# A change to a kernel

A Trainium2 kernel in raw Bass. Each change is traced through the code before it is run; then its result is given, and at the end why.

## The inputs

From the reference program:

~~~python
D_MODEL = 1024
BATCH = 1
SEQ = 256
DEPTH = 2
N_HEADS = 16
HEAD_DIM = D_MODEL // N_HEADS
ROPE_DIM = HEAD_DIM // 4
ROPE_THETA = 500000.0
NSA_KV_HEADS = 4
NSA_GROUP = N_HEADS // NSA_KV_HEADS
CMP_BLOCK = 32
CMP_STRIDE = 16
CMP_HIDDEN = 256
SEL_BLOCK = 64
SEL_TOPK = 16
WINDOW = 512
NSA_Q_CHUNK = 128
NSA_Q_DIM = N_HEADS * HEAD_DIM
NSA_KV_DIM = NSA_KV_HEADS * HEAD_DIM
NSA_IN = NSA_Q_DIM + 6 * NSA_KV_DIM + 3 * N_HEADS
MOBA_BLOCK = 256
MOBA_TOPK = 3
MOBA_Q_CHUNK = 64
D_FF = -(-8 * D_MODEL // (3 * 256)) * 256
ALPHA = (2 * DEPTH) ** 0.25
BETA = (8 * DEPTH) ** -0.25
N_NSA = (DEPTH + 1) // 2
N_MOBA = DEPTH // 2
LN_EPS = 1e-5
LARGE = 1e30
kernel_name = 'hybrid_nsa_moba_deepnorm'
~~~

The reference program's inputs, by name, type and shape:

~~~text
x: float32 [1, 256, 1024]
positions: int32 [1, 256]
nsa_w_in: float32 [1, 1024, 2608]
nsa_w_o: float32 [1, 1024, 1024]
nsa_ck_pos: float32 [1, 32, 64]
nsa_ck_w1: float32 [1, 2048, 256]
nsa_ck_w2: float32 [1, 256, 64]
nsa_cv_pos: float32 [1, 32, 64]
nsa_cv_w1: float32 [1, 2048, 256]
nsa_cv_w2: float32 [1, 256, 64]
moba_w_in: float32 [1, 1024, 3072]
moba_w_o: float32 [1, 1024, 1024]
ffn_wg: float32 [2, 1024, 2816]
ffn_wu: float32 [2, 1024, 2816]
ffn_wd: float32 [2, 2816, 1024]
ln1_g: float32 [2, 1024]
ln1_b: float32 [2, 1024]
ln2_g: float32 [2, 1024]
ln2_b: float32 [2, 1024]
~~~

## The kernel

This version passes the check below. Parts that the changes do not touch are left out, as marked.

~~~python
import math
from contextlib import ExitStack
import numpy as np
import concourse.bass as bass
from concourse import mybir
S = 256
D = 1024
HD = 64
NH = 16
KV = 4
HALF = 2
P = 128
KT = D // P
FF = 2816
FC = 256
NFC = FF // FC
CB = 32
CS = 16
NCMP = (S - CB) // CS + 1
HID = 256
ROPE = HD // 4
THETA = 500000.0
ALPHA = (2 * 2) ** 0.25
EPS = 1e-5
SCALE = HD ** -0.5
NEG = -1e30
UNIT = 2048
RAW = 3
SLOTS = 4
NSA_CHUNKS = 5
MOBA_CHUNKS = 6
U_NSA = 0
U_WO0 = U_NSA + 2 * NSA_CHUNKS
U_FF0 = U_WO0 + 4
U_MOBA = U_FF0 + 3 * NFC
U_WO1 = U_MOBA + 2 * MOBA_CHUNKS
U_FF1 = U_WO1 + 4
UNITS = U_FF1 + 3 * NFC
NSA_JOBS = 16
MOBA_JOBS = 8
JOBS = NSA_JOBS + MOBA_JOBS
def build(nc, x_rows, x_cols, stream, w_gates, w1, w2, cpos, positions, norms, out):
# ... lines 43 to 46 left out
    ALU = mybir.AluOpType
    ACT = mybir.ActivationFunctionType
    AX = mybir.AxisListType
    with ExitStack() as ctx:
        def sb(name, shape, dt=f32):
            return ctx.enter_context(nc.sbuf_tensor(name, shape, dt))
        def sem(name):
            return ctx.enter_context(nc.semaphore(name))
        raw = sb("raw", [P, RAW, UNIT])
        w_hi = sb("w_hi", [P, SLOTS, UNIT], f32r)
        w_lo = sb("w_lo", [P, SLOTS, UNIT], f32r)
        x = sb("x", [P, HALF, D])
        a_hi = sb("a_hi", [P, HALF, KT, P], f32r)
        a_lo = sb("a_lo", [P, HALF, KT, P], f32r)
# ... lines 61 to 69 left out
        h_rows = arena[:, 6656:7168].rearrange("p (h n) -> p h n", h=HALF)
# ... lines 71 to 76 left out
        h_hi = sb("h_hi", [P, HALF, 2, P], f32r)
        h_lo = sb("h_lo", [P, HALF, 2, P], f32r)
# ... lines 79 to 96 left out
        sums = sb("sums", [P, JOBS, HALF, 2])
# ... lines 98 to 106 left out
        ident = sb("ident", [P, P])
# ... lines 108 to 121 left out
        ps = ctx.enter_context(nc.psum_tensor("ps", [P, 8, 512], f32))
        raw_in = [sem(f"raw_in{s}") for s in range(RAW)]
        hi_ready = sem("hi_ready")
        lo_ready = sem("lo_ready")
        w_used = sem("w_used")
# ... lines 127 to 177 left out
        first_sums = sem("first_sums")
        first_silu = sem("first_silu")
        first_h = sem("first_h")
        last_sums = sem("last_sums")
        last_silu = sem("last_silu")
        last_h = sem("last_h")
        last_hT = sem("last_hT")
        last_hi_ready = sem("last_hi_ready")
        last_lo_ready = sem("last_lo_ready")
        h_ready = sem("h_ready")
        hT_done = sem("hT_done")
        h_hi_ready = sem("h_hi_ready")
        h_lo_ready = sem("h_lo_ready")
        sums_done = sem("sums_done")
        var_ready = sem("var_ready")
        rstd_ready = sem("rstd_ready")
        x_ready = sem("x_ready")
        centred = sem("centred")
        first_half_scaled = sem("first_half_scaled")
        first_half_out = sem("first_half_out")
        xT_done = sem("xT_done")
        v_step = sem("v_step")
        g_step = sem("g_step")
        stored = sem("stored")
        block = ctx.enter_context(nc.Block())
        SMALL = 6
        A_X, A_O0, A_N0, A_N1, A_O1 = 4, 12, 16, 20, 28
        KC, Q0, Q1, KS, MQ0, MQ1, MK0, MK1 = range(8)
        X_QUARTERS = ((0, 0), (1, 0), (0, 1), (1, 1))
        def nsa_job(i):
            t, branch = i // 2, i % 2
            s = branch * KV + t // 2
            return t, s, (64 * s, 64 * s), branch == 0, branch == 1
        def moba_job(i):
            return i, i, (128 * i, 128 * i + 64), True, True
        FIRST_ODD_JOB = 4
        NSA = dict(jobs=NSA_JOBS, job=nsa_job, j0=0, a0=A_X, u=U_WO0)
        MOBA = dict(jobs=MOBA_JOBS, job=moba_job, j0=NSA_JOBS, a0=A_N1, u=U_WO1)
        MOBA_BANKS = [0, 2, 0, 2, 6, 6]
        CHUNK_BANKS = ((3, 1), (0, 3))
        AT_ONCE = 4
        TURN_UNITS = 3 * AT_ONCE
        SUM_BANK = [(2, 3, 0, 1), (4, 5, 6, 7)] * 2
        TURN_BANK = [(4, 5, 6, 7), (0, 1, 4, 5)] * 2
        PIECES = (((0, 1), (1, 2), (2, 3), (3, 4)), ((0, 2), (2, 4)), ((0, 2), (2, 4)))
        OPEN_BEFORE = (0, 3, 4)
        OPEN_PIECES = 5
        WARM_UP = 25
        OUT_PIECES = ((0, 0, 512), (0, 512, 1024), (1, 0, 512), (1, 512, 768), (1, 768, 1024))
        def open_piece(u, n):
            return OPEN_BEFORE[u] + n
        def last_piece(u, n):
            return n == len(PIECES[u]) - 1
        acc_flat = ps[:, :, :].rearrange("p b n -> p (b n)")
        pT_ps = ps[:, 4:6, 0:384].rearrange("p q (n r) -> p n q r", r=HD)
        def x_quarter(of, q):
            half, part = X_QUARTERS[q]
            return of[:, half, 512 * part:512 * (part + 1)]
        a_hi_flat = a_hi[:, :, :, :].rearrange("p h k r -> p h (k r)")
        a_lo_flat = a_lo[:, :, :, :].rearrange("p h k r -> p h (k r)")
        set_ps = ps[:, 4:6, :].rearrange("p b (t r) -> p (b t) r", r=S)
        hT_ps = ps[:, 2, :].rearrange("p (h t r) -> p h t r", h=HALF, t=2)
        def last_hT_ps(half):
            return ps[:, 2 + half, 0:FC].rearrange("p (t r) -> p t r", t=2)
        def s_bank(b, h):
            return 2 * (1 - b) + h
        def out_ps(t):
            return ps[:, 6 + t % 2, 0:S].rearrange("p (h r) -> p h r", h=HALF)
        def set_target(k, lo, hi):
            if k in (Q0, Q1, MQ0, MQ1):
                i = k - MQ0 if k >= MQ0 else k - Q0
                return qT[lo:hi, 4 * i:4 * i + 4, :]
            i = k - MK0
            return kk[lo:hi, 4 * i:4 * i + 4, :]
        @block.sync
        def _(sp):
            def load_x(q):
                sp.dma_start(x_quarter(x_cols_raw, q), x_quarter(x_cols, q)).then_inc(xT_in[q], 16)
            def load_piece(u, n):
                k0, k1 = PIECES[u][n]
                at = slice(512 * k0, 512 * k1)
                landed = raw_in[u] if last_piece(u, n) else piece_in[open_piece(u, n)]
                sp.dma_start(raw[:, u, at], stream[u, :, at]).then_inc(landed, 16)
# ... lines 261 to 276 left out
            with sp.Fori(1, UNITS // RAW) as t:
                for s in range(RAW):
                    sp.wait_ge(lo_ready, (t - 1) * RAW + s + 1)
                    unit = stream[bass.ds(t * RAW + s, 1), :, :].rearrange("a p n -> (a p) n")
                    sp.dma_start(raw[:, s, :], unit).then_inc(raw_in[s], 16)
            for n, (half, lo, hi) in enumerate(OUT_PIECES):
                if half == 0:
# ... lines 284 to 291 left out
            def link(ins):
                steps[0] += 1
                ins.then_inc(g_step, 1)
                gp.wait_ge(g_step, steps[0])
# ... lines 296 to 342 left out
            def load_gain(l):
                gp.dma_start(gain[:, 0, :], norms[l, 0:1, :].to_broadcast([P, D])).then_inc(gain_in, 16)
                gp.dma_start(gain[:, 1, :], norms[l, 1:2, :].to_broadcast([P, D])).then_inc(gain_in, 16)
            def finish_first_half():
                for n, (of, lo, hi) in enumerate(OUT_PIECES[0:2]):
                    gp.wait_ge(first_half_scaled, n + 1)
                    nc.gpsimd.tensor_tensor(x[:, 0, lo:hi], x[:, 0, lo:hi], gain[:, 1, lo:hi], ALU.add).then_inc(first_half_out, 1)
            def roots(l):
                for half in range(HALF):
                    gp.wait_ge(var_ready, 2 * l + half + 1)
                    nc.gpsimd.tensor_tensor(rstd[:, l, half:half + 1], var_eps[:, l, half:half + 1],
                                            minus_half[:, :], ALU.pow).then_inc(rstd_ready, 1)
                    if l == 3 and half == 0:
                        finish_first_half()
            def rows_done(sets):
                gp.wait_ge(turned, sets)
# ... lines 359 to 371 left out
        def _(act):
            units = [0]
            def copy(dst, src, scale=1.0):
                return nc.scalar.activation(dst, src, ACT.Copy, scale=scale)
            def round_unit(u, later=0):
                act.wait_ge(raw_in[u % RAW], 16 * TURN_UNITS // RAW * later + 16 * (u // RAW + 1))
                if u >= SLOTS:
                    act.wait_ge(w_used, TURN_UNITS * later + (u - SLOTS + 1))
                copy(w_hi[:, u % SLOTS, :], raw[:, u % RAW, :]).then_inc(hi_ready, 1)
            def round_half_unit(u, part):
                at = slice(1024 * part, 1024 * (part + 1))
                if part == 0:
                    act.wait_ge(raw_in[u % RAW], 16 * (u // RAW + 1))
                    act.wait_ge(w_used, u - SLOTS + 1)
                copy(w_hi[:, u % SLOTS, at], raw[:, u % RAW, at]).then_inc(piece_hi if part == 0 else hi_ready, 1)
                if part == 1:
                    units[0] = u + 1
            def round_to(end):
                for u in range(units[0], end):
                    round_unit(u)
                units[0] = max(units[0], end)
            def copy_set(k):
                act.wait_ge(turned, k + 1)
                copy(set_target(k, 0, HD), set_ps[0:HD]).then_inc(set_a, 1)
            def copy_keys():
                act.wait_ge(turned, KS + 1)
                copy(kk[0:HD, 0:8:2, :], set_ps[0:HD])
                copy(kk[HD:P, 0:8:2, :], set_ps[0:HD]).then_inc(set_a, 1)
# ... lines 400 to 404 left out
            def x_hi(q):
                act.wait_ge(xT_in[q], 16)
                copy(x_quarter(a_hi_flat, q), x_quarter(x_cols_raw, q)).then_inc(a_hi_ready, 1)
            def part_hi(u, n):
                k0, k1 = PIECES[u][n]
                at = slice(512 * k0, 512 * k1)
                if last_piece(u, n):
                    act.wait_ge(raw_in[u], 16)
                else:
                    act.wait_ge(piece_in[open_piece(u, n)], 16)
                copy(w_hi[:, u, at], raw[:, u, at]).then_inc(hi_ready if last_piece(u, n) else piece_hi, 1)
            x_hi(0)
            for n in range(4):
# ... lines 418 to 429 left out
            def load_w1(piece):
                at = slice(CS // 2 * (piece % 2), CS // 2 * (piece % 2 + 1))
                act.dma_start(w1_sb[:, piece // 2, at], w1[:, piece // 2, at]).then_inc(w1_in, 16)
            load_w1(0)
            act.wait_ge(small_in, 16 * SMALL)
            copy(wg_hi[:, :, :], wg_raw[:, :, :]).then_inc(wg_hi_ready, 1)
            load_w1(1)
            act.wait_ge(w_used, 2)
            copy(rows[:, 0, :, :], ps[:, 0:2, :]).then_inc(evac, 1)
            round_to(5)
            load_w1(2)
            load_w1(3)
            act.wait_ge(w_used, 4)
            copy(rows[:, 1, :, :], ps[:, 2:4, :], SCALE).then_inc(evac, 1)
            round_to(6)
            act.wait_ge(gatesT_done, 1)
            act.wait_ge(consts, 1)
            copy(hid_rows[0:96, :], ps[0:96, 0, 0:S]).then_inc(gatesT_ready, 1)
            round_to(8)
            copy_set(Q0)
# ... lines 450 to 453 left out
            round_to(9)
            act.wait_ge(w_used, 6)
            copy(rows[:, 0, :, :], ps[:, 0:2, :], SCALE).then_inc(evac, 1)
            round_to(10)
            act.wait_ge(hid_done, 1)
# ... lines 459 to 467 left out
            round_to(11)
            act.wait_ge(w_used, 8)
            copy(rows[:, 1, :, :], ps[:, 2:4, :]).then_inc(evac, 1)
            act.wait_ge(s_cmp_ready, 1)
            nc.scalar.activation(e_cmp[:, :, :, :], e_cmp[:, :, :, :], ACT.Exp).then_inc(e_cmp_ready, 1)
            copy_keys()
            round_to(U_WO0 + 2)
            act.wait_ge(e_cmpT_done, 1)
            copy(e_cmpT, ps[:, 1, :].rearrange("p (b h r) -> p b h r", b=2, h=HALF)).then_inc(e_cmpT_ready, 1)
            act.dma_start(x[:, :, :], x_rows).then_inc(x_in, 16)
            def attend(jobs, job, j0, a0, u, evacuate_values):
# ... lines 479 to 492 left out
                def outputs_hi(i):
                    act.wait_ge(pv_done, j0 + i + 1)
                    t = job(i)[0]
                    copy(a_hi[:, :, t, :], out_ps(t)).then_inc(a_hi_ready, 1)
                exp(0)
                if j0 == 0:
# ... lines 499 to 502 left out
                for i in range(jobs):
# ... lines 504 to 508 left out
                    if i >= 2:
                        act.wait_ge(pv_done, j0 + i - 1)
                    copy(probsT[:, i % 2, :].rearrange("p (n q r) -> p n q r", q=2, r=HD), pT_ps).then_inc(pT_ready, 1)
                    if i + 2 < jobs:
                        exp(i + 2)
                for i in range(jobs - 2, jobs):
                    if job(i)[4]:
                        outputs_hi(i)
            def norm_hi(l, u):
                round_to(u + 2 if l % 2 == 0 else u + 3)
                for half in range(HALF):
                    for part in range(2):
                        act.wait_ge(xT_done, 4 * l + 2 * half + part + 1)
                        copy(a_hi[:, half, 4 * part:4 * part + 4, :],
                             ps[:, TURN_BANK[l][2 * half + part], :].rearrange("p (k r) -> p k r", k=4)
                             ).then_inc(a_hi_ready, 1)
                    if half == 0:
                        round_to(u + 4)
            def ffn(u0, c0):
                def silu_of(c, whole):
                    act.wait_ge(w_used, whole)
                    nc.scalar.activation(silu[:, :, :], ps[:, 0:2, 0:FC], ACT.Silu).then_inc(silu_ready, 1)
                def silu_half(half, bank):
                    return nc.scalar.activation(silu[:, half, :], ps[:, bank, 0:FC], ACT.Silu)
                def hidden_hi(c):
                    act.wait_ge(hT_done, c0 + c + 1)
                    copy(h_hi[:, :, :, :], hT_ps).then_inc(h_hi_ready, 1)
                act.wait_ge(first_sums, u0 // U_FF1 + 1)
                silu_half(0, CHUNK_BANKS[0][0]).then_inc(first_silu, 1)
                act.wait_ge(w_used, u0 + 2)
                silu_half(1, CHUNK_BANKS[0][1]).then_inc(silu_ready, 1)
                round_to(u0 + 5)
                hidden_hi(0)
                round_to(u0 + 6)
                act.wait_ge(w_used, u0 + 4)
                silu_half(0, CHUNK_BANKS[1][0])
                silu_half(1, CHUNK_BANKS[1][1]).then_inc(silu_ready, 1)
                round_to(u0 + 8)
                hidden_hi(1)
                round_to(u0 + 9)
                with act.Fori(0, (NFC - 3) // AT_ONCE) as t:
                    for j in range(AT_ONCE):
                        c, at = AT_ONCE * t + (2 + j), u0 + 3 * (2 + j)
                        round_unit(at + 3, t)
                        silu_of(c, TURN_UNITS * t + (at + 1))
                        round_unit(at + 4, t)
                        hidden_hi(c)
                        round_unit(at + 5, t)
# ... lines 557 to 560 left out
                silu_half(0, 0).then_inc(last_silu, 1)
                act.wait_ge(w_used, u0 + 3 * c + 1)
                silu_half(1, 1).then_inc(silu_ready, 1)
                act.wait_ge(last_hT, u0 // U_FF1 + 1)
                copy(last_hi[:, 0, :, :], last_hT_ps(0)).then_inc(last_hi_ready, 1)
                if u0 < U_FF1:
                    round_half_unit(u0 + 3 * c + 4, 0)
                act.wait_ge(hT_done, c0 + c + 1)
                copy(last_hi[:, 1, :, :], last_hT_ps(1)).then_inc(h_hi_ready, 1)
                if u0 < U_FF1:
                    round_half_unit(u0 + 3 * c + 4, 1)
            def nsa_values(half):
                if half == 0:
                    act.wait_ge(first_values, 1)
                else:
                    act.wait_ge(w_used, U_WO0)
                last = copy(values[:, half, 0:512], ps[:, 6 + half, :])
                if half == 1:
                    last.then_inc(evac, 1)
            def moba_values(n):
                act.wait_ge(w_used, U_MOBA + 2 * (4 + n) + 2)
                copy(values[:, :, 512 * n:512 * (n + 1)], ps[:, 6:8, :]).then_inc(evac, 1)
            attend(**NSA, evacuate_values=nsa_values)
            norm_hi(0, U_FF0)
            ffn(U_FF0, 0)
            norm_hi(1, U_MOBA)
            for n in range(MOBA_CHUNKS - 1):
                if 2 <= n:
                    copy_set(MQ0 + n - 2)
                round_to(min(U_MOBA + 2 * n + 5, U_WO1))
                act.wait_ge(w_used, U_MOBA + 2 * n + 2)
                b = n % 2
                if n in (2, 3):
                    act.wait_ge(turned, MQ0 + n - 1)
                if n < 4:
                    copy(rows[:, b, :, :], ps[:, 2 * b:2 * b + 2, :], SCALE if n < 2 else 1.0).then_inc(evac, 1)
                else:
                    moba_values(0)
# ... lines 599 to 609 left out
        def _(dve):
            steps = [0]
            units = [0]
            def link(ins):
                steps[0] += 1
                ins.then_inc(v_step, 1)
                dve.wait_ge(v_step, steps[0])
            def step(ins):
                steps[0] += 1
                ins.then_inc(v_step, 1)
                return steps[0]
            def minus(dst, a, b):
                return nc.vector.tensor_tensor(dst, a, b, ALU.subtract)
            def rest_of_unit(u, later=0):
                dve.wait_ge(hi_ready, TURN_UNITS * later + (u + 1))
                minus(w_lo[:, u % SLOTS, :], raw[:, u % RAW, :], w_hi[:, u % SLOTS, :].bitcast(f32)).then_inc(lo_ready, 1)
            def rest_of_half_unit(u, part, done):
                at = slice(1024 * part, 1024 * (part + 1))
                if part == 0:
                    dve.wait_ge(piece_hi, OPEN_PIECES + done)
                else:
                    dve.wait_ge(hi_ready, u + 1)
                ins = minus(w_lo[:, u % SLOTS, at], raw[:, u % RAW, at], w_hi[:, u % SLOTS, at].bitcast(f32))
                if part == 1:
                    ins.then_inc(lo_ready, 1)
                    units[0] = u + 1
            def rest_to(end):
                for u in range(units[0], end):
                    rest_of_unit(u)
                units[0] = max(units[0], end)
            def rotate(b, chunks, count, heads):
                dve.wait_ge(evac, chunks)
                r = rows[:, b, :, 0:heads * HD].rearrange("p h (n d) -> p h n d", d=HD)
                t, u = turn[:, 0, :, 0:heads, :], turn[:, 1, :, 0:heads, :]
                def wide(table, lo, hi):
                    return table[:, :, lo:hi].unsqueeze(2).to_broadcast([P, HALF, heads, hi - lo])
                nc.vector.tensor_tensor(t, r[:, :, :, 0:16], wide(cos2, 0, 16), ALU.mult)
                nc.vector.tensor_tensor(u[:, :, :, 0:8], r[:, :, :, 8:16], wide(sin2, 0, 8), ALU.mult)
                link(nc.vector.tensor_tensor(u[:, :, :, 8:16], r[:, :, :, 0:8], wide(sin2, 8, 16), ALU.mult))
                nc.vector.tensor_tensor(r[:, :, :, 0:16], t, u, ALU.add).then_inc(roped, 1)
                dve.wait_ge(roped, count)
            def copy_set(k):
                dve.wait_ge(turned, k + 1)
                nc.vector.tensor_copy(set_target(k, HD, P), set_ps[HD:P]).then_inc(set_v, 1)
            def copy_keys():
                dve.wait_ge(turned, KS + 1)
                nc.vector.tensor_copy(kk[0:HD, 1:8:2, :], set_ps[HD:P])
                nc.vector.tensor_copy(kk[HD:P, 1:8:2, :], set_ps[HD:P]).then_inc(set_v, 1)
            def x_lo(q):
                dve.wait_ge(a_hi_ready, q + 1)
                minus(x_quarter(a_lo_flat, q), x_quarter(x_cols_raw, q),
                      x_quarter(a_hi_flat, q).bitcast(f32)).then_inc(a_lo_ready, 1)
            def part_lo(u, n):
                k0, k1 = PIECES[u][n]
                at = slice(512 * k0, 512 * k1)
                if last_piece(u, n):
                    dve.wait_ge(hi_ready, u + 1)
                else:
                    dve.wait_ge(piece_hi, open_piece(u, n) + 1)
                minus(w_lo[:, u, at], raw[:, u, at],
                      w_hi[:, u, at].bitcast(f32)).then_inc(lo_ready if last_piece(u, n) else piece_lo, 1)
# ... lines 671 to 689 left out
            ROUND = 1.5 * 2.0 ** 23
# ... lines 691 to 698 left out
            LIMIT = 3.1415925
# ... lines 700 to 766 left out
            def attend(jobs, job, j0, a0, u):
                def row_maxima(i):
                    b = i % 2
                    dve.wait_ge(s_ready, j0 + i + 1)
                    for half in range(HALF):
                        keys = P * (half + 1)
                        last = nc.vector.tensor_reduce(
                            neg_max[:, j0 + i, half, :],
                            ps[:, s_bank(b, 0):s_bank(b, 1) + 1, P * half:P * half + keys], AX.X, ALU.max, negate=True)
                    last.then_inc(max_ready, 1)
# ... lines 777 to 792 left out
                def outputs_lo(i):
                    t = job(i)[0]
                    dve.wait_ge(a_hi_ready, a0 + t + 1)
                    minus(a_lo[:, :, t, :], out_ps(t), a_hi[:, :, t, :].bitcast(f32)).then_inc(a_lo_ready, 1)
                row_maxima(0)
                if j0 == 0:
# ... lines 799 to 816 left out
            def norm(l, u, a0):
                def quarter_sums(half, part):
                    if half == 1 and (part == 1 or l % 2 == 0):
                        dve.wait_ge(w_used, u - 1 + part)
                    else:
                        dve.wait_ge(sums_done, 5 * (l // 2) + 2 * (l % 2) + 2 * half + part + 1)
                def add_residual(half, part):
                    at = slice(512 * part, 512 * (part + 1))
                    quarter_sums(half, part)
                    return step(nc.vector.scalar_tensor_tensor(x[:, half, at], x[:, half, at], ALPHA,
                                                               ps[:, SUM_BANK[l][2 * half + part], :], ALU.mult, ALU.add))
                def quarter_statistics(half, part):
                    dve.wait_ge(v_step, add_residual(half, part))
                    return step(nc.vector.bn_stats(bn[:, part, :], x[:, half, 512 * part:512 * (part + 1)]))
                def last_quarter_statistics(half):
                    dve.wait_ge(v_step, quarter_statistics(half, 1))
                    aggregated = step(nc.vector.bn_aggr(mean_var[:, l, half, :], bn[:, :, :].rearrange("p a b -> p (a b)")))
                    dve.wait_ge(v_step, aggregated)
                    nc.vector.tensor_scalar(var_eps[:, l, half:half + 1], mean_var[:, l, half, 1:2],
                                            EPS, None, ALU.add).then_inc(var_ready, 1)
# ... lines 837 to 855 left out
                def columns_lo(half, part):
                    dve.wait_ge(a_hi_ready, a0 + 2 * half + part + 1)
                    minus(a_lo[:, half, 4 * part:4 * part + 4, :],
                          ps[:, TURN_BANK[l][2 * half + part], :].rearrange("p (k r) -> p k r", k=4),
                          a_hi[:, half, 4 * part:4 * part + 4, :].bitcast(f32)).then_inc(a_lo_ready, 1)
                dve.wait_ge(gain_in, 32 * (l + 1))
                if l == 0:
# ... lines 863 to 865 left out
                finish(0)
                if l < 3:
                    rest_to(u + 1)
                    columns_lo(0, 0)
                    columns_lo(0, 1)
                quarter_statistics(1, 0)
                if l < 3:
                    rest_to(u + 2)
                last_quarter_statistics(1)
                finish(1)
                if l < 3:
                    rest_to(u + 3)
                    columns_lo(1, 0)
                    columns_lo(1, 1)
            def ffn(u0, c0):
                def hidden(c):
                    dve.wait_ge(silu_ready, c0 + c + 1)
                    nc.vector.tensor_tensor(h_rows[:, :, :], silu[:, :, :], ps[:, 0:2, FC:2 * FC],
                                            ALU.mult).then_inc(h_ready, 1)
                def hidden_lo(c):
                    dve.wait_ge(h_hi_ready, c0 + c + 1)
                    minus(h_lo[:, :, :, :], hT_ps, h_hi[:, :, :, :].bitcast(f32)).then_inc(h_lo_ready, 1)
                def last_lo_half(half):
                    return minus(last_lo[:, half, :, :], last_hT_ps(half), last_hi[:, half, :, :].bitcast(f32))
                def hidden_half(half, bank):
                    return nc.vector.tensor_tensor(h_rows[:, half, :], silu[:, half, :], ps[:, bank, FC:2 * FC], ALU.mult)
                dve.wait_ge(first_silu, u0 // U_FF1 + 1)
                hidden_half(0, CHUNK_BANKS[0][0]).then_inc(first_h, 1)
                dve.wait_ge(silu_ready, c0 + 1)
                hidden_half(1, CHUNK_BANKS[0][1]).then_inc(h_ready, 1)
                rest_to(u0 + 5)
                hidden_lo(0)
                rest_to(u0 + 6)
                dve.wait_ge(silu_ready, c0 + 2)
                hidden_half(0, CHUNK_BANKS[1][0])
                hidden_half(1, CHUNK_BANKS[1][1]).then_inc(h_ready, 1)
                rest_to(u0 + 8)
                hidden_lo(1)
                rest_to(u0 + 9)
                with dve.Fori(0, (NFC - 3) // AT_ONCE) as t:
                    for j in range(AT_ONCE):
                        c, at = AT_ONCE * t + (2 + j), u0 + 3 * (2 + j)
                        rest_of_unit(at + 3, t)
# ... lines 909 to 916 left out
                hidden_half(0, 0).then_inc(last_h, 1)
                dve.wait_ge(silu_ready, c0 + c + 1)
                hidden_half(1, 1).then_inc(h_ready, 1)
                dve.wait_ge(last_hi_ready, u0 // U_FF1 + 1)
                last_lo_half(0).then_inc(last_lo_ready, 1)
                if u0 < U_FF1:
                    rest_of_half_unit(u0 + 3 * c + 4, 0, 1)
                dve.wait_ge(h_hi_ready, c0 + c + 1)
                last_lo_half(1).then_inc(h_lo_ready, 1)
                if u0 < U_FF1:
                    rest_of_half_unit(u0 + 3 * c + 4, 1, 1)
# ... lines 928 to 946 left out
        def _(pe):
            def product(dst, hi, lo, m_hi, m_lo, start, stop):
                nc.tensor.matmul(dst, hi, m_hi, start=start, stop=False)
                nc.tensor.matmul(dst, hi, m_lo, start=False, stop=False)
                return nc.tensor.matmul(dst, lo, m_hi, start=False, stop=stop)
            def rows_by_weights(u, unit, half, bank, tiles=range(4)):
                s = u % SLOTS
                for k in tiles:
                    at = slice(512 * k, 512 * (k + 1))
                    kt = 4 * unit + k
                    last = product(ps[:, bank, :], a_hi[:, half, kt, :], a_lo[:, half, kt, :],
                                   w_hi[:, s, at], w_lo[:, s, at], start=kt == 0, stop=kt == KT - 1)
                return last
            def one_unit(u, unit, banks, halves=(0, 1), count=None):
                pe.wait_ge(lo_ready, (u if count is None else count) + unit + 1)
                for half in halves:
                    last = rows_by_weights(u + unit, unit, half, banks[half])
                if 1 in halves:
                    last.then_inc(w_used, 1)
            def chunk(u, banks, count=None):
                for unit in range(2):
                    one_unit(u, unit, banks, count=count)
            def turn_x(l, half):
                for part in range(2):
                    pe.wait_ge(x_ready, 4 * l + 2 * half + part + 1)
                    for k in range(4 * part, 4 * part + 4):
                        at = 512 * TURN_BANK[l][2 * half] + P * k
                        last = nc.tensor.transpose(acc_flat[:, at:at + P], x[:, half, P * k:P * (k + 1)], ident[:, :])
                    last.then_inc(xT_done, 1)
            def high_products(u, bank, tiles):
                for k in tiles:
                    at = slice(512 * k, 512 * (k + 1))
                    for rows_of in (a_hi, a_lo):
                        nc.tensor.matmul(ps[:, bank, :], rows_of[:, 0, k, :], w_hi[:, u % SLOTS, at],
                                         start=k == 0 and rows_of is a_hi, stop=False)
            def low_products(u, bank):
                for k in range(4):
                    nc.tensor.matmul(ps[:, bank, :], a_hi[:, 0, k, :], w_lo[:, u % SLOTS, 512 * k:512 * (k + 1)],
                                     start=False, stop=False)
            def first_chunk(u, ready, l, banks, next_bank):
                for half in range(HALF):
                    for unit in range(2):
                        pe.wait_ge(a_lo_ready, ready + 2 * half + unit + 1)
                        pe.wait_ge(lo_ready, u + unit + 1)
                        last = rows_by_weights(u + unit, unit, half, banks[half])
                        if half == 1:
                            last.then_inc(w_used, 1)
                    if half == 0:
                        if l % 2 == 0:
                            last.then_inc(first_sums, 1)
                            pe.wait_ge(var_ready, 2 * l + 2)
                        pe.wait_ge(hi_ready, u + 3)
                        high_products(u + 2, next_bank, range(2))
                        turn_x(l, 1)
                        high_products(u + 2, next_bank, range(2, 4))
                        pe.wait_ge(lo_ready, u + 3)
                        low_products(u + 2, next_bank)
            def set_free(k):
                if k > Q0:
                    pe.wait_ge(set_a, k - Q0)
                pe.wait_ge(set_v, k)
            def turn_rows(k, b):
                for t in range(4):
                    for half in range(HALF):
                        last = nc.tensor.transpose(set_ps[:, t, P * half:P * (half + 1)],
                                                   rows[:, b, half, P * t:P * (t + 1)], ident[:, :])
                last.then_inc(turned, 1)
# ... lines 1014 to 1017 left out
            def one_product(rows_of, weights_of, u, k, half, start=False, stop=False):
                kt = 4 * u + k
                return nc.tensor.matmul(ps[:, half, :], rows_of[:, half, kt, :], weights_of[:, u, 512 * k:512 * (k + 1)],
                                        start=start, stop=stop)
# ... lines 1022 to 1041 left out
            def second_rows(u):
                pe.wait_ge(a_hi_ready, 2 * u + 2)
                for k in range(4):
                    one_product(a_hi, w_hi, u, k, 1, start=u == 0 and k == 0)
                    one_product(a_hi, w_lo, u, k, 1)
                pe.wait_ge(a_lo_ready, 2 * u + 2)
                for k in range(4):
                    last = one_product(a_lo, w_hi, u, k, 1, stop=u == 1 and k == 3)
                last.then_inc(w_used, 1)
# ... lines 1051 to 1151 left out
            def turn_probs(i_all):
                b = i_all % 2
                pe.wait_ge(p_scaled, i_all + 1)
                if i_all > 0:
                    pe.wait_ge(pT_ready, i_all)
                blocks_of = [256 * half + h * P * (half + 1) for h in range(2) for half in range(HALF)]
                blocks_of += [256 + h * S + P for h in range(2)]
                for n, at in enumerate(blocks_of):
                    for part in range(2):
                        of = slice(HD * part, HD * (part + 1))
                        last = nc.tensor.transpose(pT_ps[:, n, part, :], probs[of, b, at:at + P], ident[of, of])
                last.then_inc(pT_done, 1)
# ... lines 1164 to 1180 left out
            def attend(jobs, job, j0, a0, u):
                for i in range(jobs):
                    if i + 2 < jobs:
                        scores(job, j0, i + 2)
                    else:
                        c = i - (jobs - 2)
                        if c == 0:
                            pe.wait_ge(a_lo_ready, a0 + 3)
                            pe.wait_ge(p_ready, j0 + jobs - 1)
                        pe.wait_ge(lo_ready, u + c + 1)
                        rows_by_weights(u + c, 0, 0, SUM_BANK[0][c], tiles=range(3))
                        pe.wait_ge(a_lo_ready, a0 + 4)
                        rows_by_weights(u + c, 0, 0, SUM_BANK[0][c], tiles=range(3, 4))
                    turn_probs(j0 + i)
                    if i == 1:
                        pe.wait_ge(evac, NSA_CHUNKS + (MOBA_CHUNKS if j0 > 0 else 0))
                        if j0 == 0:
                            pe.wait_ge(e_cmpT_ready, 1)
# ... lines 1199 to 1201 left out
            def output_weights(u, a0, l):
                for unit in range(2, 4):
                    pe.wait_ge(lo_ready, u + unit + 1)
                    pe.wait_ge(a_lo_ready, a0 + 7)
                    rows_by_weights(u + unit, 1, 0, SUM_BANK[l][unit - 2], tiles=range(3))
                    pe.wait_ge(a_lo_ready, a0 + 8)
                    rows_by_weights(u + unit, 1, 0, SUM_BANK[l][unit - 2], tiles=range(3, 4)).then_inc(sums_done, 1)
                for unit in range(4):
                    if unit == 2:
                        turn_x(l, 0)
                    rows_by_weights(u + unit, unit // 2, 1, SUM_BANK[l][2 + unit % 2]).then_inc(w_used, 1)
            def ffn(u0, c0, ready, l):
                def down_part(s, half, k, hi, lo, start, stop, c):
                    at = slice(1024 * k + 512 * c, 1024 * k + 512 * (c + 1))
                    return product(ps[:, 4 + 2 * half + c, :], hi[:, half, k, :], lo[:, half, k, :],
                                   w_hi[:, s, at], w_lo[:, s, at], start=start, stop=stop)
                def down(s, start):
                    for half in range(HALF):
                        for k in range(2):
                            for c in range(2):
                                last = down_part(s, half, k, h_hi, h_lo, start and k == 0, False, c)
                    last.then_inc(w_used, 1)
                def turn_hidden(c):
                    pe.wait_ge(h_ready, c0 + c + 1)
                    for half in range(HALF):
                        for t in range(2):
                            last = nc.tensor.transpose(hT_ps[:, half, t, :], h_rows[:, half, P * t:P * (t + 1)], ident[:, :])
                    last.then_inc(hT_done, 1)
                def turn_last_hidden(half):
                    for t in range(2):
                        last = nc.tensor.transpose(last_hT_ps(half)[:, t, :], h_rows[:, half, P * t:P * (t + 1)], ident[:, :])
                    return last
                def step(c, at, later):
                    chunk(at - 1, (0, 1), count=later + (at - 1))
                    pe.wait_ge(h_lo_ready, c0 + c)
                    pe.wait_ge(lo_ready, later + (at + 2))
                    down((at + 1) % SLOTS, False)
                    turn_hidden(c)
                first_chunk(u0, ready, l, CHUNK_BANKS[0], CHUNK_BANKS[1][0])
                pe.wait_ge(first_h, u0 // U_FF1 + 1)
                rows_by_weights(u0 + 2, 0, 1, CHUNK_BANKS[1][1]).then_inc(w_used, 1)
                turn_hidden(0)
                pe.wait_ge(lo_ready, u0 + 4)
                for half in range(HALF):
                    last = rows_by_weights(u0 + 3, 1, half, CHUNK_BANKS[1][half])
                last.then_inc(w_used, 1)
                pe.wait_ge(h_lo_ready, c0 + 1)
                pe.wait_ge(lo_ready, u0 + 5)
                down((u0 + 4) % SLOTS, True)
                turn_hidden(1)
                with pe.Fori(0, (NFC - 3) // AT_ONCE) as t:
                    for j in range(AT_ONCE):
                        step(AT_ONCE * t + (2 + j), u0 + 3 * (2 + j), TURN_UNITS * t)
                c = NFC - 1
                s_before, s_last = (u0 + 3 * c + 1) % SLOTS, (u0 + 3 * c + 2) % SLOTS
                one_unit(u0 + 3 * c - 1, 0, (0, 1))
                pe.wait_ge(lo_ready, u0 + 3 * c + 1)
                rows_by_weights(u0 + 3 * c, 1, 0, 0).then_inc(last_sums, 1)
                rows_by_weights(u0 + 3 * c, 1, 1, 1).then_inc(w_used, 1)
                pe.wait_ge(last_h, u0 // U_FF1 + 1)
                turn_last_hidden(0).then_inc(last_hT, 1)
                pe.wait_ge(h_lo_ready, c0 + c)
                pe.wait_ge(lo_ready, u0 + 3 * c + 2)
                for cols in range(2):
                    down_part(s_before, 0, 0, h_hi, h_lo, False, False, cols)
                pe.wait_ge(h_ready, c0 + c + 1)
                turn_last_hidden(1).then_inc(hT_done, 1)
                for cols in range(2):
                    down_part(s_before, 0, 1, h_hi, h_lo, False, False, cols)
                pe.wait_ge(last_lo_ready, u0 // U_FF1 + 1)
                pe.wait_ge(lo_ready, u0 + 3 * NFC)
                for cols in range(2):
                    for k in range(2):
                        last = down_part(s_last, 0, k, last_hi, last_lo, False, k == 1, cols)
                    last.then_inc(sums_done, 1)
                for k in range(2):
                    for cols in range(2):
                        last = down_part(s_before, 1, k, h_hi, h_lo, False, False, cols)
                last.then_inc(w_used, 1)
                pe.wait_ge(h_lo_ready, c0 + NFC)
                for cols in range(2):
                    if cols == 1 and l + 1 < 3:
                        turn_x(l + 1, 0)
                    for k in range(2):
                        last = down_part(s_last, 1, k, last_hi, last_lo, False, k == 1, cols)
                    last.then_inc(sums_done if cols == 0 else w_used, 1)
            pe.wait_ge(lo_ready, 10)
            rows_by_weights(9, 1, 0, 6).then_inc(first_values, 1)
            pe.wait_ge(set_a, KS)
# ... lines 1291 to 1300 left out
            scores(nsa_job, 0, 1)
            rows_by_weights(9, 1, 1, 7, tiles=range(2, 4)).then_inc(w_used, 1)
            attend(**NSA)
            output_weights(U_WO0, A_X, 0)
# ... lines 1305 to 1327 left out
def _unit(block):
    return block.reshape(-1, P, block.shape[-1]).transpose(1, 0, 2).reshape(P, -1)
def _columns(w, lo, hi):
    return [_unit(w[512 * i:512 * (i + 1), lo:hi]) for i in range(2)]
def _output(w):
    cols = [_columns(w, 512 * c, 512 * (c + 1)) for c in range(2)]
    return [cols[c][tiles] for tiles in range(2) for c in range(2)]
def _network(wg, wu, wd):
    units = []
    for c in range(NFC):
        at = slice(FC * c, FC * (c + 1))
        units += _columns(np.concatenate([wg[:, at], wu[:, at]], axis=1), 0, 2 * FC)
        if c > 0:
            units.append(_unit(wd[FC * (c - 1):FC * c]))
    units.append(_unit(wd[FC * (NFC - 1):]))
    return units
def kernel(x, positions, nsa_w_in, nsa_w_o, nsa_ck_pos, nsa_ck_w1, nsa_ck_w2, nsa_cv_pos, nsa_cv_w1, nsa_cv_w2,
# ... lines 1345 to 1350 left out
    part = [w_in[:, kv + 256 * i:kv + 256 * (i + 1)] for i in range(6)]
# ... lines 1352 to 1360 left out
    def halves(w):
        return w.reshape(2, CS, HD, -1).transpose(0, 2, 1, 3).reshape(P, CS, -1)
# ... lines 1363 to 1377 left out
    for name, value in arrays.items():
        arrays[name] = np.ascontiguousarray(value)
        ins[name] = nc.dram_tensor(name, arrays[name].shape, mybir.dt.from_np(arrays[name].dtype),
                                   kind="ExternalInput").ap()
    out = nc.dram_tensor("out", [HALF, P, D], mybir.dt.float32, kind="ExternalOutput").ap()
# ... lines 1383 to 1387 left out
~~~

## The check

Each version is built for the chip and then run in the instruction-level simulator with its race detector on. The run must end, and the outputs must be finite and agree with the reference within bounds. A version can fail by a data race, a semaphore race, a deadlock, NaN or inf, wrong values, a read of memory that it has not written, or a refusal by the build. The simulator fills memory that was never written with NaN and refuses most reads of bytes that still belong to an earlier tile.

## Change 1, to the kernel above

~~~diff
--- before.py
+++ after.py
@@ -236,7 +236,10 @@
         a_hi_flat = a_hi[:, :, :, :].rearrange("p h k r -> p h (k r)")
         a_lo_flat = a_lo[:, :, :, :].rearrange("p h k r -> p h (k r)")
         set_ps = ps[:, 4:6, :].rearrange("p b (t r) -> p (b t) r", r=S)
-        hT_ps = ps[:, 2, :].rearrange("p (h t r) -> p h t r", h=HALF, t=2)
+        first_hT_ps = ps[:, 2, :].rearrange("p (h t r) -> p h t r", h=HALF, t=2)
+        hT_ps = ps[:, 2:4, 0:256].rearrange("p q (n r) -> p n q r", r=HD)
+        def by_parts(of):
+            return of[:, :, :, :].rearrange("p h t (q r) -> p (h t) q r", r=HD)
         def last_hT_ps(half):
             return ps[:, 2 + half, 0:FC].rearrange("p (t r) -> p t r", t=2)
         def s_bank(b, h):
@@ -532,7 +535,10 @@
                     return nc.scalar.activation(silu[:, half, :], ps[:, bank, 0:FC], ACT.Silu)
                 def hidden_hi(c):
                     act.wait_ge(hT_done, c0 + c + 1)
-                    copy(h_hi[:, :, :, :], hT_ps).then_inc(h_hi_ready, 1)
+                    if isinstance(c, int) and c == 0:
+                        copy(h_hi[:, :, :, :], first_hT_ps).then_inc(h_hi_ready, 1)
+                    else:
+                        copy(by_parts(h_hi), hT_ps).then_inc(h_hi_ready, 1)
                 act.wait_ge(first_sums, u0 // U_FF1 + 1)
                 silu_half(0, CHUNK_BANKS[0][0]).then_inc(first_silu, 1)
                 act.wait_ge(w_used, u0 + 2)
@@ -884,7 +890,10 @@
                                             ALU.mult).then_inc(h_ready, 1)
                 def hidden_lo(c):
                     dve.wait_ge(h_hi_ready, c0 + c + 1)
-                    minus(h_lo[:, :, :, :], hT_ps, h_hi[:, :, :, :].bitcast(f32)).then_inc(h_lo_ready, 1)
+                    if isinstance(c, int) and c == 0:
+                        minus(h_lo[:, :, :, :], first_hT_ps, h_hi[:, :, :, :].bitcast(f32)).then_inc(h_lo_ready, 1)
+                    else:
+                        minus(by_parts(h_lo), hT_ps, by_parts(h_hi).bitcast(f32)).then_inc(h_lo_ready, 1)
                 def last_lo_half(half):
                     return minus(last_lo[:, half, :, :], last_hT_ps(half), last_hi[:, half, :, :].bitcast(f32))
                 def hidden_half(half, bank):
@@ -1221,26 +1230,63 @@
                             for c in range(2):
                                 last = down_part(s, half, k, h_hi, h_lo, start and k == 0, False, c)
                     last.then_inc(w_used, 1)
+                def turn_first_hidden():
+                    pe.wait_ge(h_ready, c0 + 1)
+                    for half in range(HALF):
+                        for t in range(2):
+                            last = nc.tensor.transpose(first_hT_ps[:, half, t, :], h_rows[:, half, P * t:P * (t + 1)], ident[:, :])
+                    last.then_inc(hT_done, 1)
                 def turn_hidden(c):
                     pe.wait_ge(h_ready, c0 + c + 1)
                     for half in range(HALF):
                         for t in range(2):
-                            last = nc.tensor.transpose(hT_ps[:, half, t, :], h_rows[:, half, P * t:P * (t + 1)], ident[:, :])
+                            for part in range(2):
+                                on = slice(HD * part, HD * (part + 1))
+                                last = nc.tensor.transpose(hT_ps[:, 2 * half + t, part, :],
+                                                           h_rows[on, half, P * t:P * (t + 1)], ident[on, on])
                     last.then_inc(hT_done, 1)
                 def turn_last_hidden(half):
                     for t in range(2):
                         last = nc.tensor.transpose(last_hT_ps(half)[:, t, :], h_rows[:, half, P * t:P * (t + 1)], ident[:, :])
                     return last
+                def crossed_rows(s, unit, first):
+                    for k in range(4):
+                        kt, at = 4 * unit + k, slice(512 * k, 512 * (k + 1))
+                        for n, (rows_of, weights_of) in enumerate(((a_hi, w_hi), (a_hi, w_lo), (a_lo, w_hi))):
+                            for part in range(2):
+                                on, half = slice(HD * part, HD * (part + 1)), first ^ part
+                                last = nc.tensor.matmul(ps[:, half, :], rows_of[on, half, kt, :], weights_of[on, s, at],
+                                                        start=first == 0 and kt == 0 and n == 0,
+                                                        stop=first == 1 and kt == KT - 1 and n == 2)
+                    return last
+                def crossed_down(s, half_of, c):
+                    for k in range(2):
+                        at = slice(1024 * k + 512 * c, 1024 * k + 512 * (c + 1))
+                        for rows_of, weights_of in ((h_hi, w_hi), (h_hi, w_lo), (h_lo, w_hi)):
+                            for part in range(2):
+                                on, half = slice(HD * part, HD * (part + 1)), half_of ^ part
+                                last = nc.tensor.matmul(ps[:, 4 + 2 * half + c, :], rows_of[on, half, k, :],
+                                                        weights_of[on, s, at], start=False, stop=False)
+                    return last
                 def step(c, at, later):
-                    chunk(at - 1, (0, 1), count=later + (at - 1))
+                    s0, s1, s_down = (at - 1) % SLOTS, at % SLOTS, (at + 1) % SLOTS
+                    pe.wait_ge(lo_ready, later + at)
+                    crossed_rows(s0, 0, 0)
+                    pe.wait_ge(lo_ready, later + (at + 1))
+                    crossed_rows(s1, 1, 0)
                     pe.wait_ge(h_lo_ready, c0 + c)
                     pe.wait_ge(lo_ready, later + (at + 2))
-                    down((at + 1) % SLOTS, False)
+                    crossed_down(s_down, 0, 0)
+                    crossed_rows(s0, 0, 1).then_inc(w_used, 1)
+                    crossed_rows(s1, 1, 1).then_inc(w_used, 1)
+                    crossed_down(s_down, 0, 1)
+                    crossed_down(s_down, 1, 0)
+                    crossed_down(s_down, 1, 1).then_inc(w_used, 1)
                     turn_hidden(c)
                 first_chunk(u0, ready, l, CHUNK_BANKS[0], CHUNK_BANKS[1][0])
                 pe.wait_ge(first_h, u0 // U_FF1 + 1)
                 rows_by_weights(u0 + 2, 0, 1, CHUNK_BANKS[1][1]).then_inc(w_used, 1)
-                turn_hidden(0)
+                turn_first_hidden()
                 pe.wait_ge(lo_ready, u0 + 4)
                 for half in range(HALF):
                     last = rows_by_weights(u0 + 3, 1, half, CHUNK_BANKS[1][half])
~~~

### Trace

**Step 1. The hunks.**
- Views: the old bank 2 view becomes `first_hT_ps`. `hT_ps` becomes banks 2 and 3, columns 0:256, shape [128, 4, 2, 64]. `by_parts` views `h_hi`/`h_lo` in that shape.
- ACT `hidden_hi`: chunk 0 reads `first_hT_ps`, others read `hT_ps` into `by_parts(h_hi)`. Semaphores are unchanged.
- DVE `hidden_lo`: the same split.
- PE: `turn_first_hidden` is new. `turn_hidden` transposes 64 rows at a time. `crossed_rows` and `crossed_down` contract 64 partitions per matmul into banks 0/1 and 4..7. `step` is reordered, with three `w_used` increments. `turn_hidden(0)` becomes `turn_first_hidden()`.

**Step 2. Do writer and reader agree on the layout?** `turn_hidden` writes `hT_ps[:, 2 * half + t, part, :]`, at bank 2+part, columns 64n..64n+63. The input is [64, 128], the output [128, 64], and `ident[on, on]` is a diagonal block, hence identity. `by_parts(h_hi)` at (n, q, r) is element 128n+64q+r, so n = 2·half+t and row 64q+r, the layout that `h_hi[:, half, k, :]` expects. All 512 elements are written. The layout is consistent.

**Step 3. Operand legality.** `hT_ps` has three free dims with strides 64, 512 and 1, which cannot merge. The Trainium skill, on DVE scalar operands, gives tensor-tensor three 3-D patterns. The passing `rotate` already uses three unmergeable free dims on `r[:, :, :, 0:16]`, where half steps 512 and head steps 64, so the count excludes the partition. There is one PSUM input, and ACT copies `pT_ps` of the same form. Stationary and moving operands both start at partition 0 or 64, and each output is 512 fp32 in one bank. These operands are legal.

**Step 4. Which branch is taken?** Calls with `c` 0 occur before the loop in both networks, since `c0` is added separately. `hidden_hi(1)` and `hidden_lo(1)` take the else branch, matching PE's `turn_hidden(1)`. In the loop `c` starts at 2, so it never means the first view. The three engines match.

**Step 5. Is bank 3 free when the split transposes reach it?** `CHUNK_BANKS` is ((3,1),(0,3)). At the first transpose, bank 3 is about to receive or has received half 1 of chunk 1 through `rows_by_weights(u0 + 2, 0, 1, 3)`, which is why bank 2 alone is used there. `turn_hidden(1)` waits `h_ready` >= c0+2, raised by `hidden_half(1, 3)`, which waited `silu_ready` c0+2. Both readers of bank 3 are finished. Bank 2's chunk 0 readers are finished by `pe.wait_ge(h_lo_ready, c0 + 1)`. The transpose clears bits in bank 3, but that sum is already consumed. Nothing is live there.

**Step 6. The sums in `crossed_rows`.** With `first=0`, part 0 gives half 0 to bank 0 and part 1 gives half 1 to bank 1. At kt 0, n 0 each starts its own bank. With `first=1`, part 0 gives half 1 to bank 1 and part 1 gives half 0 to bank 0, without start, and both stop at kt 7, n 2. Each half thus gets both 64-row parts, eight tiles and three products. Zero regions do not cross banks. `crossed_down(s, 0, c)` sends half 0 part 0 and half 1 part 1 to banks 4+c and 6+c; `half_of=1` supplies the complements. All four calls cover halves, parts, k and c once. The start came from `down(..., True)`. The values are complete.

**Step 7. Can two row tiles meet in one bank?** The Trainium skill's PSUM page warns that different row tiles in one bank at the same time collide. The (part 0, part 1) banks in a step are:
- rows first=0: (0,1), twice
- down 0,0: (4,6)
- rows first=1: (1,0), twice
- down 0,1: (5,7)
- down 1,0: (6,4)
- down 1,1: (7,5)
- transposes: (2,3)

Inside a group each row tile keeps its bank. Neighbouring groups share a bank only as rows/rows with the same assignment. Bank 1 passes from tile 64 to tile 0 across twelve matmuls of `crossed_down`; bank 6 from tile 64 to tile 0 across 48 row products and the `(5,7)` group; bank 7 across twelve. Queue order alone would not be enough, but the skill's TensorE page says matmuls start and end in program order, so a bank changes tile only after the whole intervening group. What remains is whether the detector asks for a semaphore there. The printed lines show no adjacent collision.

**Step 8. Overwriting banks 0 and 1.** Step c=2 writes both at once. `turn_hidden(1)` waited `h_ready` c0+2, after bank 0's readers, and bank 1's last reader was chunk 0's `hidden_half`. In later steps, `turn_hidden(c-1)` waited for `hidden(c-1)`, which reads both. Ordered.

**Step 9. `w_used` counts.** In the first trip u0=U_FF0 and at=u0+6. Before the step the count is u0+5 (two, one, one, one). The new increments give u0+6 after s0's second pass, u0+7 after s1's and u0+8 after the last down. `silu_of` waits for at+1 = u0+7, when both banks are complete. A middle step, c=6, has t=1, j=0 and adds 12 to each. In the last trip, c=9, units at-1..at+1 are u0+26..u0+28, and the tail begins at `one_unit(u0 + 3 * c - 1)` = u0+29. No increment precedes the last read of its slot.

**Step 10. Does holding s0 longer deadlock?** s0 is released only after `lo_ready` >= at+2, meaning unit at+1. That unit reuses the slot of at-3 and needs `w_used` >= at-2, which the preceding step gave. ACT rounds it as `at+4` of its previous trip, before `hidden_hi(c-1)`. ACT's next `round_unit(at + 3)` needs `w_used` >= at, and PE reaches it without that unit. For c=2, `round_to(u0 + 8)` and `rest_to(u0 + 8)` precede `hidden_hi(1)` and `hidden_lo(1)`. Four slots cover the three held units. DVE's loop is partly left out but unchanged. No cycle appears.

**Step 11. `h_hi`, `h_rows` and banks 2/3 later.** `hidden_hi(c)` waits `hT_done`, behind every `crossed_down` in matmul order. The next transposes follow `h_lo_ready` c0+c, so banks 2/3 have been read. In the tail, `turn_last_hidden(0)` writes bank 2 before PE's wait on `h_lo_ready`, yet after `last_h`, which strict-FIFO DVE raises behind `hidden_lo(9)`; that also waited for ACT's copy. `turn_last_hidden(1)` writes bank 3 after the `h_lo_ready` wait. Both are covered.

**Step 12. Forecast.** No fault has been found. The riskiest access is bank reuse by the opposite row tile, closed by the order `crossed_down(s_down, 0, 0)` between the passes and by matmul completion in order. A stricter detector view of it, a race, is the chief remaining doubt. The version is expected to pass.

Verdict before the run: it passes the check (chance of passing: 82 in 100).

### Result

The version failed with a data race.

~~~text
PsumBankConflict: PSUM bank conflict (core 0): PE WRITE(ps) and the earlier PE WRITE(ps) both use PSUM bank 1, partitions 0-31, and nothing orders them: the earlier instruction is PE instruction #1055 and engine PE is only synchronized with PE instructions through #1007. PSUM collision: two Tensor Engine matmuls from different row tiles (stationary operands at SBUF partitions 64 and 0, tiling mode 64x128) write the same PSUM bank quadrant (partitions 0-127 and 0-127) without ordering. The PE array runs different row tiles of one tiling mode concurrently; on trn2 this is NRT error 1004 (PSUM_COLLISION) at 4 or more fp32 columns per matmul and silently wrong sums at 1-2 columns.
Prior Instruction I-3110 :  PE Matmult out=[dt.float32@ps_set+512:[[4096, 128], [1, 512]]] in=[dt.float32r@w_hi_set+525824:[[8192, 64], [1, 512]], dt.float32r@a_lo_set+132992:[[2048, 64], [1, 128]]] start_tensor_calc=False stop_tensor_calc=False tile_size=(64, 128) tile_position=(64, 0) 
Current Instruction I-3131 :  PE Matmult out=[dt.float32@ps_set+512:[[4096, 128], [1, 512]]] in=[dt.float32r@w_hi_set+6144:[[8192, 64], [1, 512]], dt.float32r@a_hi_set+1024:[[2048, 64], [1, 128]]] start_tensor_calc=False stop_tensor_calc=False tile_size=(64, 128) tile_position=(0, 0) 
~~~

## Trying a fix

The message sets PE #1055 (I-3110, row tile 64) against I-3131 (row tile 0), both writing bank 1. By its offsets, I-3110 is the last matmul of `crossed_rows(s1, 1, 0)`: slot 0, k 3, `a_lo`, half 1, kt 7. I-3131 is the first bank 1 matmul of `crossed_rows(s0, 0, 1)` in step c=2. The 48 matmuls after #1007 are the two first passes. Step 7 of the trace took queue order as enough; the reordered `step` swaps tiles with no wait. The same slip follows in banks 4 and 6 at `crossed_down(s_down, 1, 0)`, and in 5 and 7 at `crossed_down(s_down, 1, 1)`. Each swap needs a PE wait on a completed matmul behind the bank's earlier tile. Waits at the swaps keep the split; across steps, `h_ready` and `h_lo_ready` already supply them.

~~~diff
--- before.py
+++ after.py
@@ -183,4 +183,5 @@
         last_h = sem("last_h")
         last_hT = sem("last_hT")
+        row_tiles_done = sem("row_tiles_done")
         last_hi_ready = sem("last_hi_ready")
         last_lo_ready = sem("last_lo_ready")
@@ -1269,17 +1270,20 @@
                                                         weights_of[on, s, at], start=False, stop=False)
                     return last
-                def step(c, at, later):
+                def step(c, at, later, tiles, n):
                     s0, s1, s_down = (at - 1) % SLOTS, at % SLOTS, (at + 1) % SLOTS
                     pe.wait_ge(lo_ready, later + at)
                     crossed_rows(s0, 0, 0)
                     pe.wait_ge(lo_ready, later + (at + 1))
-                    crossed_rows(s1, 1, 0)
+                    crossed_rows(s1, 1, 0).then_inc(row_tiles_done, 1)
                     pe.wait_ge(h_lo_ready, c0 + c)
                     pe.wait_ge(lo_ready, later + (at + 2))
                     crossed_down(s_down, 0, 0)
+                    pe.wait_ge(row_tiles_done, tiles + (n + 1))
                     crossed_rows(s0, 0, 1).then_inc(w_used, 1)
                     crossed_rows(s1, 1, 1).then_inc(w_used, 1)
-                    crossed_down(s_down, 0, 1)
+                    crossed_down(s_down, 0, 1).then_inc(row_tiles_done, 1)
+                    pe.wait_ge(w_used, later + (at + 1))
                     crossed_down(s_down, 1, 0)
+                    pe.wait_ge(row_tiles_done, tiles + (n + 2))
                     crossed_down(s_down, 1, 1).then_inc(w_used, 1)
                     turn_hidden(c)
@@ -1298,5 +1302,6 @@
                 with pe.Fori(0, (NFC - 3) // AT_ONCE) as t:
                     for j in range(AT_ONCE):
-                        step(AT_ONCE * t + (2 + j), u0 + 3 * (2 + j), TURN_UNITS * t)
+                        step(AT_ONCE * t + (2 + j), u0 + 3 * (2 + j), TURN_UNITS * t,
+                             2 * AT_ONCE * t, 2 * ((NFC - 3) * (u0 // U_FF1) + j))
                 c = NFC - 1
                 s_before, s_last = (u0 + 3 * c + 1) % SLOTS, (u0 + 3 * c + 2) % SLOTS
~~~

Each step raises `row_tiles_done` twice, so two trips of four steps give 16 per network, the base of the second. The wait on `w_used` at `later + (at + 1)` is met by `crossed_rows(s1, 1, 1)`, which follows the first down group. Every wait names an increment already issued by PE, so no cycle arises. The risks are a miscounted trip, one more semaphore, or a conflict at a change between 64-row and full-row matmuls; the waits at those changes make the last unlikely. Chance of passing: 87 in 100.

The patched version passed the check.

The run confirms that the waits inside `step` remove the reported race, with the row-tile split kept; it was not run on a chip. That "across steps, `h_ready` and `h_lo_ready` already supply them" rests partly on left-out loop lines of the Vector engine. The `w_used` wait also covers the 48 second-pass matmuls that follow `crossed_down(s_down, 0, 0)`, more than banks 4 and 6 need. No run tested any one of the three waits alone. The try also says that step 7 "took queue order as enough"; the step called queue order alone too little and relied on the completion of matmuls in order.

## Why change 1 failed

The deciding rule is in the message and the Trainium skill's PSUM page: software must synchronise row tiles that share a bank. Before the change, `chunk` and `down` used matmuls of all 128 rows, so no bank passed between 64-row tiles in `step`. Harm on a chip is unclear: the skill's TensorE page has matmuls completing in order, and twelve others stand between.

The trace in hindsight. Step 7 went wrong. It found the reported crossing, "Bank 1 passes from tile 64 to tile 0 across twelve matmuls of `crossed_down`", and then closed it with "a bank changes tile only after the whole intervening group". That took in-order completion on the queue as the ordering that the check wants, although the step had just cited the PSUM warning and written that queue order alone would not be enough.

Looking for a semaphore between `crossed_rows(s1, 1, 0)` and `crossed_rows(s0, 0, 1)` would have shown none raised by the first passes: `step` raises `w_used` only from `crossed_rows(s0, 0, 1)` on.

The step's table of banks is right, but its account of the crossings names only banks 1, 6 and 7: banks 0, 4 and 5 change row tile within a step too. From one step to the next the banks change tile again, but there PE waits on other engines' work behind the earlier tile's writes; the patched version adds no wait at that boundary and passed. Step 12 repeated the error by keeping the race only as a remaining doubt.

To carry over. When a change splits matmuls into row tiles and lets a PSUM bank pass, in one 32-partition quadrant, from one row tile to another of the same tiling mode, look for a semaphore wait or an explicit drain on PE that covers the earlier tile's last write. Matmuls in between and in-order completion did not satisfy this check.
